# A change to a kernel

A Trainium2 kernel in raw Bass. Each change is traced through the code before it is run; then its result is given, and at the end why.

## The inputs

From the reference program:

~~~python
D_MODEL = 1024
BATCH = 1
SEQ = 256
DEPTH = 2
N_BRANCH = 5
BRANCH_W = D_MODEL // 4
HG_HEADS = 4
HG_DK = BRANCH_W // HG_HEADS
HG_CHUNK = 64
CONF_K = 31
SC_K = 3
AT_HEADS = 4
AT_KV_HEADS = 2
AT_HD = BRANCH_W // AT_HEADS
AT_BLOCK = 128
AT_WINDOW = 128
REL_BUCKETS = 32
REL_MAX_DIST = 128
MEM_LEN = 256
MEM_HEADS = 4
MEM_HD = BRANCH_W // MEM_HEADS
EPS = 1e-6
IN_COLS = (
    BRANCH_W, BRANCH_W, BRANCH_W, BRANCH_W, BRANCH_W,
    BRANCH_W, BRANCH_W, BRANCH_W,
    BRANCH_W, BRANCH_W, BRANCH_W, BRANCH_W,
    BRANCH_W, AT_KV_HEADS * AT_HD, AT_KV_HEADS * AT_HD, BRANCH_W,
    BRANCH_W, BRANCH_W,
)
IN_WIDTH = sum(IN_COLS)
F32 = jnp.float32
HEAD_DIM = 64
ROPE_THETA = 10000.0
Q_BLOCK = 128
LN_EPS = 1e-5
NSA_HEADS = 8
NSA_KV_HEADS = 2
NSA_GROUP = NSA_HEADS // NSA_KV_HEADS
CMP_BLOCK = 32
CMP_STRIDE = 16
CMP_HIDDEN = 2 * HEAD_DIM
SLC_BLOCK = 64
SLC_TOPN = 16
WINDOW = 512
FORCE_BONUS = 1.0e4
MOBA_HEADS = 8
MOBA_BLOCK = 256
MOBA_TOPK = 3
SB_HEADS = 16
def setup_inputs(seed=0):
    out = dict(first_inputs(seed))
    for name, value in second_inputs(seed + 1).items():
        if name != "x":
            out[name + "_2"] = value
    return out
def setup_inputs(seed=0):
    import zlib
    import numpy as np
    out = dict(_drawn_inputs(seed))
    spreads = {}
    factors = {'conf_ln_b': 4.198,
     'attn_sink': 50.099,
     'mem_norm': 4.721,
     'nsa_cmp_pos_k_2': 64.0,
     'nsa_cmp_pos_v_2': 42.163,
     'moe_b_grp_2': 21.747,
     'moe_b_rt_2': 25.899,
     'hg_lb_logits': 2.794,
     'conf_dw_b': 4.245,
     'conf_ln_g': 3.189,
     'hg_onorm': 2.695,
     'rel_bias': 3.022}
    for name, (base, spread) in spreads.items():
        noise = np.random.default_rng([zlib.crc32(name.encode()), seed]).standard_normal(out[name].shape)
        drawn = base * np.exp(spread * noise) if base else spread * noise
        out[name] = jnp.asarray(drawn.astype(out[name].dtype))
    for name, factor in factors.items():
        out[name] = (out[name] * factor).astype(out[name].dtype)
    return out
~~~

## The kernel

This version passes the check below. Parts that the changes do not touch are left out, as marked.

~~~python
import math
from contextlib import ExitStack
import numpy as np
import concourse.bass as bass
from concourse import mybir
F32 = mybir.dt.float32
F32R = mybir.dt.float32r
I32 = mybir.dt.int32
U32 = mybir.dt.uint32
ALU = mybir.AluOpType
ACT = mybir.ActivationFunctionType
AX_X = mybir.AxisListType.X
# ... lines 13 to 16 left out
RING = 3
# ... lines 18 to 39 left out
def build(nc, io, out_dram, stop=None):
    x_d, mem_d = io["x"], io["mem"]
    DEPTH, D = io["norm_pre"].shape
    S = x_d.shape[1]
    M = mem_d.shape[1]
    W = io["conf_ln_g"].shape[1]
    CONF_K, SC_K = io["conf_dw_w"].shape[1], io["sc_w"].shape[1]
    NBR = io["w_gate"].shape[1]
    AT_HEADS = io["attn_sink"].shape[1]
    REL_BUCKETS = io["rel_bias"].shape[0]
    T, KT, CT = S // P, D // P, W // P
    HD = 64
# ... lines 52 to 57 left out
    with ctx:
        sb = lambda name, shape, dt=F32: ctx.enter_context(nc.sbuf_tensor(name, shape, dt))
        sem = lambda name: ctx.enter_context(nc.semaphore(name))
# ... lines 61 to 76 left out
        early = sb("early", [P, 9 * P + T * S])
        ident, mean64 = early[:, 0:P], early[:, P:2 * P]
        dmask = early[:, 2 * P:9 * P].rearrange("p (i n) -> p i n", i=7)
        causal = early[:, 9 * P:9 * P + T * S].rearrange("p (t n) -> p t n", t=T)
        ones = sb("ones", [P, P])
        meanW = sb("meanW", [P, P])
# ... lines 83 to 103 left out
        rwH, rwL = (sb(name, [P, KT, io["moe_b_grp_2"].shape[1] + io["moe_w_gate_2"].shape[1]], F32R)
                    for name in ("rwH", "rwL"))
        n_exp = io["moe_w_gate_2"].shape[1]
# ... lines 107 to 114 left out
        ones_row = ones[:, 0:1].to_broadcast([P, S])
        banks = [ctx.enter_context(nc.psum_tensor(f"bank{i}", [P, 512], F32)) for i in range(8)]
        N_EXP, HID = io["moe_w_gate_2"].shape[1], io["moe_w_gate_2"].shape[3]
        N_GRP = io["moe_b_grp_2"].shape[1]
        GE = N_EXP // N_GRP
        NL = N_GRP + N_EXP
        CMP_BLOCK = io["nsa_cmp_pos_k_2"].shape[1]
# ... lines 122 to 169 left out
        filled = [sem(f"bank{i}_filled") for i in range(8)]
# ... lines 171 to 174 left out
        consts_made, rstd_ready, normed, memL_ready, tanh_ready, fe_ready, lnf_ready = map(
            sem, ("consts_made", "rstd_ready", "normed", "memL_ready", "tanh_ready", "fe_ready", "lnf_ready"))
# ... lines 177 to 196 left out
        items = {}
        turn = [0]
        def open_bank(pe, key, hold=False):
            b = turn[0]
            while b in held:
                b = (b + 1) % 8
            turn[0] = (b + 1) % 8
            if uses[b]:
                pe.wait_ge(emptied[b], uses[b])
            uses[b] += 1
            items[key] = (b, uses[b])
            if hold:
                held.add(b)
            return banks[b]
        def fills(key):
            held.discard(items[key][0])
            splits_by[key] = len(splits)
            return filled[items[key][0]], 1
        def filled_at(key):
            return filled[items[key][0]], items[key][1]
        def empties(key):
            return emptied[items[key][0]], 1
# ... lines 219 to 237 left out
            n = len(splits)
            splits.append(len(chunks))
            chunks.append((parts, last_item, n, width))
            pe.wait_ge(split_ready, n + 1)
            return wH[:, n % 2, :], wL[:, n % 2, :]
        def rows8(w, c0, n, at=0):
            return (at, n, w[:, c0:c0 + n].rearrange("(k p) n -> p k n", p=P))
        PROWS, n_plain = {}, 0
        for l in range(DEPTH):
            for name, n in (("npre", KT // CT), ("nmem", KT // CT), ("dw", CONF_K), ("dwb", 1), ("lng", 1), ("lnb", 1),
                            ("scw", SC_K), ("lb", 2), ("onorm", 1)):
                PROWS[name, l] = n_plain
                n_plain += n
        n_rows = n_plain + CMP_BLOCK // 2
        assert n_rows <= P and io["param_rows"].shape[0] == n_rows
        def pcol(name, j, r=0):
            return PC[:, j, PROWS[name] + r:PROWS[name] + r + 1]
        rel_d = nc.dram_tensor("rel_spread", (AT_HEADS, P, 512), F32, kind="Internal")
        block = ctx.enter_context(nc.Block())
        AKV = 13
        BR_HG, BR_CF, BR_SC, BR_AT, BR_MEM = range(5)
        ORDER = (BR_SC, BR_HG, BR_MEM, BR_AT, BR_CF)
        PRE = ("cb", "ca", "cz")
        FILL = (("sc", "sv"), ("sb",), ("sz", "mq"), ("mk",), ("mv", "mz"), ("aq",), ("ak",), ("az",),
                ("hz",))
        COL = dict(hq=0, hf=1, hb=2, hi=3, hz=4, ca=5, cb=6, cz=7, sb=8, sc=9, sv=10, sz=11, aq=12, az=14, mq=15,
                   mz=16)
        GATE_SEQ = [(n, j) for n in ORDER for j in range(NCH)]
        LEVELS = [128, 64, 32, 16, 8, 4, 2, 1, 0]
        ASTEPS = 2 * HEADS + 2
        TAPS = [(j, k) for j in range(CT) for k in range(CONF_K)]
        MEAN_AT, VAR_AT, CONF_AT = 7, 10, 12
        TAP_PLAN = [1] * (len(LEVELS) - 1) + [2] * ASTEPS
        TAP_PLAN += [-(-(len(TAPS) - sum(TAP_PLAN)) // MEAN_AT)] * MEAN_AT
        head_slot = lambda h: h // 2 + 2 * (h % 2)
        SOFT = [(kind, 2 * a + b) for a in range(NSA_H // 2) for kind in ("slc", "win") for b in range(2)]
        SOFT += [("moba", h) for h in range(MOBA_H)]
        comb = rt[:, 0:2 * N_EXP].rearrange("p (t e) -> p t e", t=T)
        def out_key(i):
            kind, h = SOFT[i]
            return ("fo", h // 2 + (NSA_H // 2 if kind == "moba" else 0))
        last_soft = {out_key(i): i for i in range(len(SOFT))}
        n_late = 4
        SHARED = (0, 3, 4)
        down_done, pads_made = map(sem, ("down_done", "pads_made"))
        n_x = 2 if stop == "block1" else 4 if stop == "moe0" else 2 + 2 * DEPTH
        @block.tensor
# ... lines 285 to 290 stand in the diff
                    if (first, second)[t] is not None:
                        eng.wait_ge((first, second)[t], nth(pe, (first, second)[t]))
                    for i in range(KT // 2):
                        for k in range(2):
                            last = nc.tensor.transpose(open_[i][:, k * S + t * P:k * S + (t + 1) * P],
                                                       src[:, t, (2 * i + k) * P:(2 * i + k + 1) * P], ident)
                        if t == T - 1:
                            last.then_inc(*fills((tag, i)))
            def transposed(tag):
                return [emptied_at((tag, i)) for i in range(KT // 2)]
            def columns(key, parts, token_major=False, width=CW, arrivals=None):
                w_h, w_l = (a.rearrange("p (k n) -> p k n", k=KT) for a in next_split(eng, parts, key, width))
                ps = open_bank(eng, key)
                for m in range(2):
                    for k in range(KT):
                        if arrivals and m == 0 and k % 2 == 0:
                            eng.wait_ge(*arrivals[k // 2])
                        if token_major:
                            terms = [(h[:, k, m * P:(m + 1) * P], w[:, k, 0:width])
                                     for h, w in ((hH, w_h), (hH, w_l), (hL, w_h))]
                        else:
                            terms = [(w[:, k, m * P:(m + 1) * P], h[:, k, :])
                                     for w, h in ((w_h, hH), (w_h, hL), (w_l, hH))]
                        for i, (a, b) in enumerate(terms):
                            last = mm(ps[:, m * CW:m * CW + (width if token_major else S)], a, b,
                                      start=k == 0 and i == 0, stop=k == KT - 1 and i == 2)
                last.then_inc(*fills(key))
            def keys_values(key_k, key_v, parts):
                w_h, w_l = (a.rearrange("p (k n) -> p k n", k=KT) for a in next_split(eng, parts, key_v))
                ps = open_bank(eng, key_k)
                for k in range(KT):
                    for i, (w, h) in enumerate(((w_h, hH), (w_h, hL), (w_l, hH))):
                        last = mm(ps[:, 0:S], w[:, k, 0:P], h[:, k, :], start=k == 0 and i == 0,
                                  stop=k == KT - 1 and i == 2)
                last.then_inc(*fills(key_k))
                ps = open_bank(eng, key_v)
                for m in range(T):
                    for k in range(KT):
                        for i, (h, w) in enumerate(((hH, w_h), (hH, w_l), (hL, w_h))):
                            last = mm(ps[:, m * CW:m * CW + P], h[:, k, m * P:(m + 1) * P], w[:, k, P:2 * P],
                                      start=k == 0 and i == 0, stop=k == KT - 1 and i == 2)
                last.then_inc(*fills(key_v))
            def memory_columns(key, parts, token_major):
                w = next_chunk(eng, parts, key).rearrange("p (k n) -> p k n", k=KT)
                ps = open_bank(eng, key)
                for m in range(2):
                    for k in range(KT):
                        a, b = (MT[:, k, m * P:(m + 1) * P], w[:, k, :]) if token_major else \
# ... lines 339 to 344 stand in the diff
            for j in range(CT):
                last = nc.tensor.transpose(ps[:, j * P:j * P + n_rows], PR[0:n_rows, j * P:(j + 1) * P],
# ... lines 347 to 353 stand in the diff
                        eng.wait_ge(memL_ready, nth(pe, memL_ready))
                        memory_columns((key, l), [rows8(w_kv, 0, W)], False)
                    elif key == "mv":
                        memory_columns((key, l), [rows8(w_kv, W, W)], True)
                    elif key == "ak":
                        keys_values(("ak", l), ("av", l), [rows8(w_in, c0, W)])
                    else:
                        columns((key, l), [rows8(w_in, COL[key] * W, W)], key == "hi", arrivals=arrivals)
                def gate(g):
                    n, j = GATE_SEQ[g]
                    columns(("gate", l, g), [rows8(io["w_gate"][l, n], j * CW, CW)])
                def level(i):
                    eng.wait_ge(level_ops, nth(pe, level_ops))
                    K_, Q_ = KL[i % 2], QL[i % 2]
                    both = [open_bank(eng, ("lev", l, i, par)) for par in range(2)]
                    for hh in range(2):
                        for q in range(2):
                            if LEVELS[i] == P:
                                s0, t0 = (P, 0) if q == 0 else (0, P)
                            else:
                                s0 = t0 = q * P
                            o = hh * S
                            for par in range(2):
                                r0 = par * HD
                                last = mm(both[par][:, (2 * hh + q) * P:(2 * hh + q + 1) * P],
                                          K_[r0:r0 + HD, o + s0:o + s0 + P], Q_[r0:r0 + HD, o + t0:o + t0 + P],
                                          start=True, stop=True)
                                if hh == 1 and q == 1:
                                    last.then_inc(*fills(("lev", l, i, par)))
                def att_qk(i):
                    kind, h = ("mem", i) if i < HEADS else ("win", i - HEADS)
                    if i == 0:
                        eng.wait_ge(*emptied_at(("mk", l)))
                        eng.wait_ge(*emptied_at(("mq", l)))
                    if i == HEADS:
                        eng.wait_ge(*emptied_at(("aq", l)))
                        eng.wait_ge(*emptied_at(("ak", l)))
                    ct = h // 2
                    q_, k_ = (mq, mk) if kind == "mem" else (aq, akd)
                    kt = ct if kind == "mem" else h // (AT_HEADS // 2)
                    both = [open_bank(eng, ("qk", l, i + a)) for a in range(2)]
                    for t in range(T):
                        for a in range(2):
                            r0 = a * HD
                            last = mm(both[a][:, t * S:(t + 1) * S],
                                      q_[r0:r0 + HD, ct * S + t * P:ct * S + (t + 1) * P],
                                      k_[r0:r0 + HD, kt * S:(kt + 1) * S], start=True, stop=True)
                            if t == T - 1:
                                last.then_inc(*fills(("qk", l, i + a)))
                def att_transpose(i):
                    eng.wait_ge(probs_ready, nth(pe, probs_ready))
                    key = ("pt", l, i)
                    ps = open_bank(eng, key)
                    for s in range(T):
                        for t in range(T):
                            last = nc.tensor.transpose(ps[:, s * S + t * P:s * S + (t + 1) * P],
                                                       L[:, i % 2, t, s * P:(s + 1) * P], ident)
                    last.then_inc(*fills(key))
                def att_pv(i):
# ... lines 413 to 415 left out
                    ps = open_bank(eng, key, hold=True) if h == 0 else banks[items[key][0]]
# ... lines 417 to 422 left out
                    for s in range(T):
                        for a in range(2):
                            v_ = MV[:, s, (h + a) * HD:(h + a + 1) * HD] if i < HEADS else \
                                AV[:, s, ct * HD:(ct + 1) * HD]
                            last = mm(ps[a * HD:(a + 1) * HD, ct * S:(ct + 1) * S], v_, PT[:, a, s, :],
# ... lines 428 to 446 left out
                ps = open_bank(eng, key)
                for ct in range(HEADS // 2):
                    for s in range(T):
                        for h in (2 * ct, 2 * ct + 1):
                            r0 = (h % 2) * HD
                            rhs = SC[:, head_slot(h), 1:4:2, :] if s == 0 else SC[:, head_slot(h), 0:3:2, :]
                            last = mm(ps[r0:r0 + HD, ct * S:(ct + 1) * S], HV[:, s, h * HD:(h + 1) * HD], rhs,
                                      start=s == 0, stop=s == T - 1)
                last.then_inc(*fills(key))
                if l == 0:
                    eng.wait_ge(rel_loaded, 32)
                    eng.wait_ge(consts_made, nth(pe, consts_made))
                    for h in range(AT_HEADS):
                        ps = open_bank(eng, ("rel", h))
                        mm(ps[:, :], relrow[0:REL_BUCKETS + 1, h:h + 1].to_broadcast([REL_BUCKETS + 1, P]), reltab,
                           start=True, stop=True).then_inc(*fills(("rel", h)))
                for i in range(ASTEPS):
# ... lines 464 to 467 left out
                    if i == 1:
                        eng.wait_ge(*emptied_at(("ho", l)))
                        key = ("hms", l)
                        ps = open_bank(eng, key)
                        mm(ps[:, :], mean64, KL[0], start=True, stop=True).then_inc(*fills(key))
# ... lines 473 to 477 left out
                for n in ORDER:
                    if n in (BR_MEM, BR_AT):
                        eng.wait_ge(*emptied_at(("pv", l, (BR_MEM, BR_AT).index(n))))
                    else:
                        eng.wait_ge(y_ready, nth(pe, y_ready))
                    b = l * NBR + g // NCH
                    eng.wait_ge(branch_loaded[b % 2], 16 * (b // 2 + 1))
                    wb = wb_slots[b % 2].rearrange("p (k n) -> p k n", k=CT)
                    for j in range(NCH):
                        key = ("br", l, g)
                        ps = open_bank(eng, key)
                        for m in range(2):
                            for k in range(CT):
                                last = mm(ps[:, m * S:(m + 1) * S], wb[:, k, (2 * j + m) * P:(2 * j + m + 1) * P],
                                          YT[:, n, k, :], start=k == 0, stop=k == CT - 1)
                        last.then_inc(*fills(key))
                        g += 1
                        if g + GSLOTS - 1 < len(GATE_SEQ):
                            gate(g + GSLOTS - 1)
                        if g == MEAN_AT:
                            eng.wait_ge(conv_ready, nth(pe, conv_ready))
                            key = ("cmean", l)
                            ps = open_bank(eng, key)
                            for j in range(CT):
                                last = mm(ps[:, 0:S], meanW[:, :], convc[:, j * S:(j + 1) * S], start=j == 0, stop=j == CT - 1)
                            last.then_inc(*fills(key))
                        if g == VAR_AT:
                            eng.wait_ge(cf_sq, nth(pe, cf_sq))
                            key = ("cvar", l)
                            ps = open_bank(eng, key)
                            for j in range(CT):
                                last = mm(ps[:, 0:S], meanW[:, :], QL[0][:, j * S:(j + 1) * S], start=j == 0,
                                          stop=j == CT - 1)
                            last.then_inc(*fills(key))
                for j in range(NCH):
                    columns(("out", l, j), [rows8(io["w_out"][l], j * CW, CW)], True,
                            arrivals=[(merged, nth(pe, merged)) for _ in range(NCH)] if j == 0 else None)
            if stop == "block1":
                return
            w_ab = io["ab_w_in_2"][0]
            HW_ = 2 * HD
            o_kc, o_vc, o_ks, o_vs, o_kw, o_vw = (NSA_H * HD + KV * HD * i for i in range(6))
            o_ga = NSA_H * HD + 6 * KV * HD
            o_qm = o_ga + 3 * NSA_H
            o_km, o_vm = o_qm + MOBA_H * HD, o_qm + 2 * MOBA_H * HD
            def turned(i):
                if i == 0:
                    eng.wait_ge(late_loaded, 16 * n_late)
                eng.wait_ge(*emptied_at(("rope", i)))
# ... lines 527 to 532 stand in the diff
            columns(("rope", 0), [rows8(w_ab, o_kc, CW)], arrivals=transposed(("xT", 0)))
            columns("ga", [rows8(w_ab, o_ga, 3 * NSA_H)], True, 3 * NSA_H)
            ropes = {1: 0, 2: CW, 3: o_ks, 4: o_kw, 5: o_qm, 6: o_qm + CW, 7: o_km, 8: o_km + CW}
            def compress(c):
                w1 = next_chunk(eng, [(0, None, io[("nsa_cmp_w1_k_2", "nsa_cmp_w1_v_2")[c]][0]
                                       .rearrange("(j p) n -> p j n", p=P))], ("cmp", c))
                w1 = w1.rearrange("p (j n) -> p j n", n=P)
                src = (KKc, VVc)[c].rearrange("p (h t) -> p h t", h=KV)
                if c == 0:
                    eng.wait_ge(roped, 1)
                else:
                    eng.wait_ge(*emptied_at(("rope", 0)))
                ps = open_bank(eng, ("cmp", c))
                nj = CMP_BLOCK // 2
                for j in range(nj):
                    mm(ps[:, 0:KV * NC_], w1[:, j, :],
                       src[:, :, 2 * j:2 * j + CMP_STRIDE * (NC_ - 1) + 1:CMP_STRIDE], start=j == 0, stop=j == nj - 1)
                for j in range(nj):
                    last = mm(ps[:, 32:33], w1[:, j, :], PC[:, c, n_plain + j:n_plain + j + 1],
                              start=j == 0, stop=j == nj - 1)
                last.then_inc(*fills(("cmp", c)))
            def second_layer(c):
                eng.wait_ge(gelu_done, nth(pe, gelu_done))
                if c == 0:
                    ps = open_bank(eng, "kcc")
                    mm(ps[:, 0:KV * NC_], w2k, gk[:, 0:KV * NC_], start=True, stop=True).then_inc(*fills("kcc"))
                else:
                    ps = open_bank(eng, "vcc")
                    for h in range(KV):
                        last = mm(ps[:, h * HD:(h + 1) * HD], GV[:, h * P:(h + 1) * P], w2v, start=True, stop=True)
                    last.then_inc(*fills("vcc"))
            for i, c0 in ropes.items():
                if i in SHARED:
                    keys_values(("rope", i), ("v", i), [rows8(w_ab, c0, CW)])
                else:
                    columns(("rope", i), [rows8(w_ab, c0, CW)])
                turned(i - 1)
                if i in (5, 6):
                    compress(i - 5)
                elif i in (7, 8):
                    second_layer(i - 7)
            for c in range(2):
                columns(("vm", c), [rows8(w_ab, o_vm + c * CW, CW)], True)
                if c == 0:
                    turned(len(ropes))
            eng.wait_ge(*emptied_at("kcc"))
            eng.wait_ge(roped, len(ropes) + 1)
            for par in range(2):
                ps = open_bank(eng, ("cl", par))
                r0 = par * HD
                for g in range(NSA_H // 2):
                    for t in range(T):
                        c = (2 * g + t) * 16
                        kv = g // 2
                        last = mm(ps[:, c:c + NC_], QA[r0:r0 + HD, g * S + t * P:g * S + (t + 1) * P],
                                  kcc[r0:r0 + HD, kv * NC_:(kv + 1) * NC_], start=True, stop=True)
                last.then_inc(*fills(("cl", par)))
            def full_qk(i):
# ... lines 591 to 595 left out
                both = [open_bank(eng, ("fq", i + b)) for b in range(2)]
                for t in range(T):
                    n = (t + 1) * P
                    for b in range(2):
                        r0 = b * HD
                        mm(both[b][:, t * S:t * S + n], q_[r0:r0 + HD, ct * S + t * P:ct * S + (t + 1) * P],
                           k_[r0:r0 + HD, kt * S:kt * S + n], start=True, stop=False)
                    for b in range(2):
                        last = mm(both[b][:, t * S + t * P:t * S + n], ident, causal[:, 0, 0:P], start=False, stop=True)
                        if t == T - 1:
                            last.then_inc(*fills(("fq", i + b)))
            def full_transpose(i):
                eng.wait_ge(probs_ready, nth(pe, probs_ready))
                a = att[i % 4].rearrange("p (t n) -> p t n", t=T)
                ps = open_bank(eng, ("fp", i))
                for s, t in ((0, 0), (0, 1), (1, 1)):
                    last = nc.tensor.transpose(ps[:, s * S + t * P:s * S + (t + 1) * P], a[:, t, s * P:(s + 1) * P],
                                               ident)
                last.then_inc(*fills(("fp", i)))
            def full_pv(i):
                kind, h = SOFT[i]
                pair = h // 2
                key = out_key(i)
                first = key not in items
                ps = open_bank(eng, key, hold=True) if first else banks[items[key][0]]
                if first and kind != "moba":
                    mm(ps[:, 0:S], VBD[:, (pair // 2) * S + (pair % 2) * P:(pair // 2) * S + (pair % 2 + 1) * P],
                       PCT[:, (pair // 2) * S:(pair // 2 + 1) * S], start=True, stop=False, skip_group_check=True)
                for b in range(2):
                    eng.wait_ge(*emptied_at(("fp", i + b)))
                for s in range(T):
                    for b in range(2):
                        if kind == "moba":
                            v_ = VM[:, s, (h + b) * HD:(h + b + 1) * HD]
                        else:
                            o = (HW_ if kind == "win" else 0) + (h // (NSA_H // KV)) * HD
                            v_ = VSW[:, s, o:o + HD]
                        last = mm(ps[b * HD:(b + 1) * HD, s * P:S], v_, attT[(i + b) % 4][:, s, s * P:S],
                                  start=kind == "moba" and s == 0, stop=s == T - 1, skip_group_check=True)
                if last_soft[key] == i + 1:
                    last.then_inc(*fills(key))
            for i in range(0, len(SOFT) + 4, 2):
                if i < len(SOFT):
                    full_qk(i)
                if i == 2:
                    eng.wait_ge(cl_ready, nth(pe, cl_ready))
                    ps = open_bank(eng, "pct")
                    for t in range(T):
                        for kv in range(KV):
                            last = nc.tensor.transpose(ps[:, kv * S + t * P:kv * S + (t + 1) * P],
                                                       LC[:, (t * KV + kv) * P:(t * KV + kv + 1) * P], ident)
                    last.then_inc(*fills("pct"))
                if 2 <= i < len(SOFT) + 2:
                    full_transpose(i - 2)
                    full_transpose(i - 1)
                if i == 4:
                    eng.wait_ge(*emptied_at("pct"))
                    eng.wait_ge(*emptied_at(("vm", 1)))
                    eng.wait_ge(*emptied_at("vcc"))
                if i >= 4:
                    full_pv(i - 4)
            for j in range(NCH):
# ... lines 658 to 663 stand in the diff
                for t in range(T):
                    for k in range(KT):
                        if t == 0 and k % 2 == 0:
                            eng.wait_ge(*transposed(("mT", l))[k // 2])
                        for i, (a, b) in enumerate(((hH, rwH), (hH, rwL), (hL, rwH))):
                            last = mm(ps[:, t * 32:t * 32 + NL], a[:, k, t * P:(t + 1) * P], b[:, k, :],
                                      start=k == 0 and i == 0, stop=k == KT - 1 and i == 2)
                last.then_inc(*fills(("rt", l)))
                wg, wu, wd = (io[n][l] for n in ("moe_w_gate_2", "moe_w_up_2", "moe_w_down_2"))
                acc = {}
                def up(e):
                    columns(("g", l, e), [rows8(wg[e], 0, HID)])
                    columns(("u", l, e), [rows8(wu[e], 0, HID)])
                def down(e):
                    end = ("acc", l, T - 1, 1) if e == N_EXP - 1 else ("down", l, e)
                    w_h, w_l = (a.rearrange("p (k n) -> p k n", k=CT) for a in next_split(
                        eng, [(0, None, wd[e].rearrange("(k p) n -> p k n", p=P))], end))
                    eng.wait_ge(h_ready, nth(pe, h_ready))
                    for t in range(T):
                        for half in range(2):
                            key = ("acc", l, t, half)
                            if e == 0:
                                acc[key] = open_bank(eng, key, hold=True)
                            for k in range(CT):
                                for i, (a, w) in enumerate(((0, w_h), (0, w_l), (1, w_h))):
                                    last = mm(acc[key][:, :], hidR[:, e % 2, a, k * S + t * P:k * S + (t + 1) * P],
                                              w[:, k, half * 512:(half + 1) * 512],
                                              start=e == 0 and k == 0 and i == 0,
                                              stop=e == N_EXP - 1 and k == CT - 1 and i == 2)
                            if e == N_EXP - 1:
                                last.then_inc(*fills(key))
                    if e < N_EXP - 1:
                        last.then_inc(down_done, 1)
                        ends[end] = down_done, own(down_done)
                up(0)
                columns(("g", l, 1), [rows8(wg[1], 0, HID)])
                eng.wait_ge(combine_ready, nth(pe, combine_ready))
                ps = open_bank(eng, ("ct", l))
                for t in range(T):
                    last = nc.tensor.transpose(ps[0:N_EXP, t * P:(t + 1) * P], comb[:, t, :], ident)
                last.then_inc(*fills(("ct", l)))
                columns(("u", l, 1), [rows8(wu[1], 0, HID)])
                eng.wait_ge(com_split, nth(pe, com_split))
                for e in range(0, N_EXP, 2):
                    ps = open_bank(eng, ("cb", l, "moe", e))
                    for a in range(2):
                        row = identR[:, e + a:e + a + 1].to_broadcast([N_EXP, P])
                        mm(ps[:, a * S:(a + 1) * S], row, comR[:, 0, :], start=True, stop=False)
                        last = mm(ps[:, a * S:(a + 1) * S], row, comR[:, 1, :], start=False, stop=True)
                    last.then_inc(*fills(("cb", l, "moe", e)))
                for e in range(N_EXP):
                    down(e)
                    if e + 2 < N_EXP:
                        up(e + 2)
            moe(0)
# ... lines 719 to 724 stand in the diff
                columns(("sk", c), [rows8(w_sb, D + c * CW, CW)])
            for c in range(NCH):
                columns(("sv2", c), [rows8(w_sb, 2 * D + c * CW, CW)], True)
            def sb_qk(h):
                ct = h // 2
                if h % 4 == 0:
                    eng.wait_ge(*emptied_at(("sq", h // 4)))
                    eng.wait_ge(*emptied_at(("sk", h // 4)))
                both = [open_bank(eng, ("sz2", h + a)) for a in range(2)]
                for s in range(T):
                    for a in range(2):
                        r0 = a * HD
                        last = mm(both[a][:, s * S:(s + 1) * S], SKT[r0:r0 + HD, ct * S + s * P:ct * S + (s + 1) * P],
                                  SQT[r0:r0 + HD, ct * S:(ct + 1) * S], start=True, stop=True)
                        if s == T - 1:
                            last.then_inc(*fills(("sz2", h + a)))
            def sb_cum(h):
                eng.wait_ge(sp_ready, nth(pe, sp_ready))
                sp = spb[h % 4]
                ps = open_bank(eng, ("sc2", h))
                mm(ps[:, 0:S], tri, sp[:, 0:S], start=True, stop=False)
                mm(ps[:, 0:S], ones[:, :], sp[:, S:2 * S], start=False, stop=True)
                mm(ps[:, S:2 * S], tri, sp[:, S:2 * S], start=True, stop=True).then_inc(*fills(("sc2", h)))
            def sb_pv(h):
                for a in range(2):
                    eng.wait_ge(w_ready, nth(pe, w_ready))
                if h % 4 == 0:
                    eng.wait_ge(*emptied_at(("sv2", h // 4)))
                key = ("so", h // 2)
                ps = open_bank(eng, key)
                for s in range(T):
                    for a in range(2):
                        last = mm(ps[a * HD:(a + 1) * HD, 0:S], SV_[:, s, (h + a) * HD:(h + a + 1) * HD],
                                  sbw[(h + a) % 8][:, s * S:(s + 1) * S], start=s == 0, stop=s == T - 1)
                last.then_inc(*fills(key))
            for i in range(0, SB_H + 4, 2):
                if i < SB_H:
                    sb_qk(i)
                if 2 <= i < SB_H + 2:
                    sb_cum(i - 2)
                    sb_cum(i - 1)
                if i >= 4:
                    sb_pv(i - 4)
            for j in range(NCH):
                columns(("mix", 1, j), [rows8(io["sb_w_out_2"][0], j * CW, CW)], True,
                        arrivals=[(out_split, KT + 2 * i + 2) for i in range(KT // 2)] if j == 0 else None)
            moe(1)
        @block.sync
        def _(sp):
            sp.wait_ge(x_loaded, 16)
            for i, (parts, _, _, _) in enumerate(chunks):
                if i >= RING:
                    _, last_item, n, _ = chunks[i - RING]
# ... lines 778 to 781 left out
                for at, n, src in parts:
                    dst = ring[:, i % RING, :].rearrange("p (k n) -> p k n", k=src.shape[1])
# ... lines 784 to 791 left out
        def _(eng):
            po = {}
            g = nc.gpsimd
            for m, value in ((ones[:, :], 1.0), (meanW[:, :], 1.0 / W), (cst[:, 0:1], EPS), (cst[:, 1:2], 1.0),
# ... lines 796 to 798 left out
            g.memset(relrow[REL_BUCKETS:REL_BUCKETS + 1, :], 1.0).then_inc(consts_made, 1)
# ... lines 800 to 836 left out
            for i in range(2 * DEPTH):
# ... lines 838 to 842 left out
                for a in range(2):
                    eng.dma_start(gain[:, a, :], io[f"ln_{kind}_{'gb'[a]}_2"][l].partition_broadcast(P))\
                        .then_inc(gain_loaded, 16)
        @block.scalar
        def _(eng):
# ... lines 848 to 853 left out
            eng.dma_start(early[:, :], io["const_early"]).then_inc(early_loaded, 16)
# ... lines 855 to 865 left out
            def copy_out(key, dst, width=512, scale=1.0, part=P):
                eng.wait_ge(*filled_at(key))
                ps = banks[items[key][0]]
                act(dst, ps[0:part, 0:width], ACT.Copy, scale=scale).then_inc(*empties(key))
# ... lines 870 to 886 left out
            eng.wait_ge(consts_made, nth(ac, consts_made))
            tiles = lambda a: a.rearrange("p (t a) s -> p t (a s)", t=T)
            for l in range(DEPTH):
# ... lines 890 to 892 left out
                if l == 0:
                    eng.wait_ge(*filled_at("params"))
                    ps = banks[items["params"][0]]
                    act(PC[:, :, 0:n_rows], ps[:, 0:CT * P].rearrange("p (j r) -> p j r", j=CT)[:, :, 0:n_rows],
                        ACT.Copy).then_inc(*empties("params"))
# ... lines 898 to 904 left out
                for d_, key in enumerate(("hf", "hb")):
                    eng.wait_ge(*filled_at((key, l)))
                    ps = banks[items[(key, l)][0]]
                    act(E2[:, d_, :], ps[:, :], ACT.Tanh, scale=0.5).then_inc(*empties((key, l)))
# ... lines 909 to 914 left out
                def projected(key):
# ... lines 916 to 918 left out
                    elif key == "cb":
                        eng.wait_ge(*filled_at((key, l)))
                        ps = banks[items[(key, l)][0]]
                        act(convc, ps[:, :], ACT.Tanh, scale=0.5).then_inc(*empties((key, l)))
                    elif key == "ak":
# ... lines 924 to 929 left out
                        ins.then_inc(*empties(("ak", l)))
                        eng.wait_ge(*filled_at(("av", l)))
                        ps = banks[items[("av", l)][0]]
                        act(AV[:, :, :], ps[:, :].rearrange("p (t n) -> p t n", t=T)[:, :, 0:2 * HD],
                            ACT.Copy).then_inc(*empties(("av", l)))
# ... lines 935 to 937 left out
                def gate(g):
# ... lines 939 to 946 left out
                    act(gates[:, n % GSLOTS, :], ps[:, :], ACT.Tanh, scale=0.5).then_inc(*empties(("gate", l, g)))
# ... lines 948 to 980 left out
                act(KL[0], ps[:, :], ACT.Square).then_inc(*empties(("ho", l)))
# ... lines 982 to 985 left out
                for i in range(ASTEPS):
                    if i < 2 * HEADS:
# ... lines 988 to 1000 left out
                        if i < HEADS:
                            ins.then_inc(*empties(("qk", l, i)))
# ... lines 1003 to 1007 left out
                    if i == 1:
# ... lines 1009 to 1011 left out
                        act(KL[0], ps[:, :], ACT.Ln, bias=cst[:, 0:1]).then_inc(*empties(("hms", l)))
# ... lines 1013 to 1027 left out
                act(QL[0][:, 0:S], ps[:, 0:S], ACT.Ln, bias=cst[:, 0:1]).then_inc(*empties(("cvar", l)))
# ... lines 1029 to 1039 left out
                for j in range(NCH):
# ... lines 1041 to 1049 left out
                    ins.then_inc(*empties(("out", l, j)))
# ... lines 1051 to 1089 left out
            ins.then_inc(*empties(("rope", 0)))
            eng.wait_ge(*filled_at("ga"))
            ps = banks[items["ga"][0]]
            act(GA, ps[:, :].rearrange("p (t n) -> p t n", t=T)[:, :, 0:3 * NSA_H], ACT.Tanh, scale=0.5).then_inc(*empties("ga"))
# ... lines 1094 to 1101 left out
            def spread_values():
# ... lines 1103 to 1110 left out
                ins.then_inc(*empties("vcc"))
            for i in range(1, 9):
# ... lines 1113 to 1116 left out
                if i in SHARED:
                    eng.wait_ge(*filled_at(("v", i)))
                    ps = banks[items[("v", i)][0]]
                    act(VSW[:, :, (i - 3) * P:(i - 2) * P], ps[:, :].rearrange("p (t n) -> p t n", t=T)[:, :, 0:P],
                        ACT.Copy).then_inc(*empties(("v", i)))
# ... lines 1122 to 1127 left out
            for c in range(2):
                eng.wait_ge(*filled_at(("vm", c)))
                ps = banks[items[("vm", c)][0]]
                act(VM[:, :, c * CW:(c + 1) * CW], ps[:, :].rearrange("p (t n) -> p t n", t=T), ACT.Copy).then_inc(*empties(("vm", c)))
            def soft_exps(i):
# ... lines 1133 to 1140 left out
                ins.then_inc(*empties(("fq", i)))
            for i in range(len(SOFT) + 3):
# ... lines 1143 to 1150 left out
                if 2 <= i < len(SOFT) + 2:
# ... lines 1152 to 1156 left out
                    act(dst[:, S + P:2 * S], ps[:, S + P:2 * S], ACT.Copy).then_inc(*empties(("fp", i - 2)))
# ... lines 1158 to 1195 left out
            for c in range(NCH):
                eng.wait_ge(*filled_at(("sv2", c)))
                ps = banks[items[("sv2", c)][0]]
                act(SV_[:, :, c * CW:(c + 1) * CW], ps[:, :].rearrange("p (t n) -> p t n", t=T), ACT.Copy).then_inc(*empties(("sv2", c)))
# ... lines 1200 to 1222 left out
        def _(eng):
# ... lines 1224 to 1226 left out
            def split_for(key, ahead=1):
                upto = min(len(splits), (splits_by[key] if key else 0) + ahead)
                for n in range(done_splits[0], upto):
                    _, _, _, width = chunks[splits[n]]
# ... lines 1231 to 1239 left out
            def low_parts(tag, name=None, l=0):
                for i in range(KT // 2):
# ... lines 1242 to 1250 left out
                    ins.then_inc(*empties((tag, i)))
# ... lines 1252 to 1266 left out
            def silu_bank(key, dst):
# ... lines 1268 to 1272 left out
                stt(dst, dst, 1.0, ps[:, :], ALU.add, ALU.mult).then_inc(*empties(key))
            flat = lambda a: a.rearrange("p c n -> p (c n)")
            eng.wait_ge(x_loaded, 16)
            eng.wait_ge(consts_made, nth(ve, consts_made))
# ... lines 1277 to 1312 left out
            for l in range(DEPTH):
# ... lines 1314 to 1340 left out
                def projected(key):
# ... lines 1342 to 1345 left out
                    elif key == "ca":
# ... lines 1347 to 1349 left out
                        tt(convs[:, :, CONF_K // 2:CONF_K // 2 + S], tiles3(ps[:, :]), tiles3(convc),
                           ALU.mult).then_inc(*empties((key, l)))
                        split_for((key, l))
                        eng.wait_ge(*emptied_at((key, l)))
                    elif key == "sv":
# ... lines 1355 to 1359 left out
                        tt(scw[:, :, 1:1 + S], tiles3(ps[:, :]), tiles3(sct), ALU.mult).then_inc(*empties((key, l)))
# ... lines 1361 to 1427 left out
                def level_scores(i):
                    h = LEVELS[i]
                    for par in range(2):
# ... lines 1431 to 1443 left out
                        ins.then_inc(*empties(("lev", l, i, par)))
                        split_for(("lev", l, i, par))
                        eng.wait_ge(*emptied_at(("lev", l, i, par)))
                def softmax_front(i):
# ... lines 1448 to 1454 left out
                    if i >= HEADS:
                        tt(Lx, ps[:, :].rearrange("p (t n) -> p t n", t=T), relb[:, i - HEADS], ALU.add).then_inc(*empties(("qk", l, i)))
# ... lines 1457 to 1498 left out
                for i in range(ASTEPS):
# ... lines 1500 to 1515 left out
                    if i in (HEADS + 1, 2 * HEADS + 1):
# ... lines 1517 to 1521 left out
                        stt(y, y, 0.5, ps[:, :], ALU.mult, ALU.mult).then_inc(*empties(("pv", l, a)))
# ... lines 1523 to 1525 left out
                def conformer_centre():
# ... lines 1527 to 1529 left out
                    tt(cc, cc, ps[:, 0:S].unsqueeze(1).to_broadcast([P, CT, S]), ALU.subtract)\
                        .then_inc(*empties(("cmean", l)))
# ... lines 1532 to 1550 left out
                for g, (n, j) in enumerate(GATE_SEQ):
# ... lines 1552 to 1565 left out
                    stt(dst if first else tmp, gs, 1.0, ps[:, :], ALU.add, ALU.mult).then_inc(*empties(("br", l, g)))
# ... lines 1567 to 1590 left out
            def layer_norm(sources, n):
                for key, t0, t1, c0, c1 in sources:
# ... lines 1593 to 1597 left out
                    stt(b, a, ALPHA, src, ALU.mult, ALU.add).then_inc(*empties(key))
# ... lines 1599 to 1657 left out
            def gelu(c):
# ... lines 1659 to 1665 left out
                ts(u, ps[:, 0:n], cmpb[:, c:c + 1], None, ALU.add).then_inc(*empties(("cmp", c)))
# ... lines 1667 to 1687 left out
            for i, dst in enumerate(dsts):
# ... lines 1689 to 1699 left out
                tt(part(spare), part(ps), sin.unsqueeze(1).to_broadcast([P, nc_, S]), ALU.mult).then_inc(*empties(("rot", i)))
# ... lines 1701 to 1746 left out
            for par in range(2):
# ... lines 1748 to 1757 left out
                ins.then_inc(*empties(("cl", par)))
# ... lines 1759 to 1792 left out
            def moe(l):
# ... lines 1794 to 1819 left out
                tt(R, ps[:, 0:64].rearrange("p (t n) -> p t n", t=T)[:, :, 0:NL],
                            rbias[:, l, :].unsqueeze(1).to_broadcast([P, T, NL]), ALU.add).then_inc(*empties(("rt", l)))
# ... lines 1822 to 1862 left out
                if l == 0:
                    v.tensor_copy(identR[:, :], ident[0:N_EXP, 0:N_EXP]).then_inc(ve_done, 1)
# ... lines 1865 to 1868 left out
                for e in range(N_EXP):
# ... lines 1870 to 1875 left out
                    stt(h, h, 1.0, ps[:, :], ALU.add, ALU.mult).then_inc(*empties(("g", l, e)))
# ... lines 1877 to 1881 left out
                    tt(h, h, ps[:, :], ALU.mult).then_inc(*empties(("u", l, e)))
# ... lines 1883 to 1900 left out
            for i in range(SB_H + 3):
                if i >= 3:
# ... lines 1903 to 1906 left out
                    tt(sbw[h % 8], sbw[h % 8], ps[:, :], ALU.subtract).then_inc(*empties(("sc2", h)))
                    split_for(("sc2", h))
                    eng.wait_ge(*emptied_at(("sc2", h)))
                if i < SB_H:
# ... lines 1911 to 1914 left out
                    tt(a, ps[:, :].rearrange("p (t n) -> p t n", t=T), sbmask, ALU.add).then_inc(*empties(("sz2", i)))
# ... lines 1916 to 1928 left out
def shape_constants(HD, T, S, N_BUCKETS, CMP_BLOCK, CMP_STRIDE, N_EXP):
# ... lines 1930 to 1932 left out
    early = [p == c, (p // HD == c // HD) / HD]
    early += [p // (1 << i) == c // (1 << i) for i in range(7)]
    early += [np.where(P * t + p[:, :, None] >= q, 0.0, NEG)]
# ... lines 1936 to 1947 left out
    return flat(early), flat(late), rel.astype(np.float32)
# ... lines 1949 to 1954 left out
def packed(inputs):
    arrays = {name: np.ascontiguousarray(inputs[name]) for name in _INS}
    D, W = arrays["x"].shape[2], arrays["conf_ln_g"].shape[1]
    rows = []
    for l in range(arrays["norm_pre"].shape[0]):
        rows += [arrays["norm_pre"][l].reshape(-1, W), arrays["mem_norm"][l].reshape(-1, W), arrays["conf_dw_w"][l],
                 arrays["conf_dw_b"][l:l + 1], arrays["conf_ln_g"][l:l + 1], arrays["conf_ln_b"][l:l + 1],
                 arrays["sc_w"][l], arrays["hg_lb_logits"][l],
                 np.tile(arrays["hg_onorm"][l:l + 1], (1, W // arrays["hg_onorm"].shape[1]))]
# ... lines 1964 to 1967 left out
    router = np.concatenate([grp, rt.transpose(0, 2, 1, 3).reshape(grp.shape[0], D, -1)], 2)
    router = router.reshape(router.shape[0], D // P, P, -1).transpose(2, 0, 1, 3)
    arrays["late_weights"] = np.concatenate([k, k, v, router.reshape(P, -1)], 1)
    arrays["router_bias"] = np.concatenate([arrays["moe_b_grp_2"],
                                            arrays["moe_b_rt_2"].reshape(grp.shape[0], -1)], 1).reshape(-1)
    HD, S, n_exp = arrays["hg_onorm"].shape[1], arrays["x"].shape[1], arrays["moe_w_gate_2"].shape[1]
    c = shape_constants(HD, S // P, S, arrays["rel_bias"].shape[0], arrays["nsa_cmp_pos_k_2"].shape[1], 16, n_exp)
    arrays["const_early"], arrays["const_late"], arrays["const_rel"] = c
    return {k: np.ascontiguousarray(a) for k, a in arrays.items()}
def kernel(**inputs):
# ... lines 1978 to 1981 left out
    for name, a in packed(inputs).items():
        arrays[f"in_{name}"] = a
        io[name] = nc.dram_tensor(f"in_{name}", a.shape, mybir.dt.from_np(a.dtype), kind="ExternalInput").ap()
    out = nc.dram_tensor("out", inputs["x"].shape, F32, kind="ExternalOutput").ap()
# ... lines 1986 to 1988 left out
~~~

## The check

Each version is built for the chip and then run in the instruction-level simulator with its race detector on. The run must end, and the outputs must be finite and agree with the reference within bounds. A version can fail by a data race, a semaphore race, a deadlock, NaN or inf, wrong values, a read of memory that it has not written, or a refusal by the build. The simulator fills memory that was never written with NaN and refuses most reads of bytes that still belong to an earlier tile. The race detector takes semaphore waits and drains, with what follows from them, as order. Queue order serves between TensorE's matmuls and transposes, except in the row-tile case below; on another engine it does not order a compute instruction's write after an earlier compute instruction's read, whatever the distance. It also counts as data races, when nothing orders them, two engines on one PSUM bank and 32-partition quadrant, reads included; two matmuls from different row tiles of one tiling mode into one bank and quadrant; and two Pool instructions in which different Q7 cores both read or both write the same 16 partitions, the cores being counted from each operand's start partition. A wait on an engine's compute instruction covers its earlier compute instructions. Most reads of SBUF or PSUM bytes last written under another tensor's name are refused, padding included.

## Change 1, to the kernel above

~~~diff
--- before.py
+++ after.py
@@ -285,6 +285,15 @@
         def _(eng):
             pe = {}
             mm = nc.tensor.matmul
+            warmed = [0]
+            def keep_busy(n, a, b):
+                key = ("busy", warmed[0])
+                warmed[0] += 1
+                ps = open_bank(eng, key)
+                for _ in range(n - 1):
+                    last = mm(ps[:, 0:b.shape[1]], a, b, start=True, stop=True)
+                last.then_inc(filled[items[key][0]], 1)
+                mm(ps[:, 0:b.shape[1]], a, b, start=True, stop=True).then_inc(*empties(key))
             def transposes(tag, src, first=None, second=None):
                 open_ = [open_bank(eng, (tag, i), hold=True) for i in range(KT // 2)]
                 for t in range(T):
@@ -339,6 +348,8 @@
                             (w[:, k, m * P:(m + 1) * P], MT[:, k, :])
                         last = mm(ps[:, m * CW:(m + 1) * CW], a, b, start=k == 0, stop=k == KT - 1)
                 last.then_inc(*fills(key))
+            eng.wait_ge(consts_made, 1)
+            keep_busy(40, ones[:, :], meanW[:, :])
             eng.wait_ge(small_loaded, 16)
             eng.wait_ge(early_loaded, 16)
             ps = open_bank(eng, "params")
@@ -347,7 +358,11 @@
                                            ident[0:n_rows, 0:n_rows])
             last.then_inc(*fills("params"))
             for l in range(DEPTH):
+                if l:
+                    keep_busy(9, ident, early[:, 0:512])
                 transposes(("hT", l), XN, half_normed, normed)
+                if l == 0:
+                    keep_busy(5, ident, early[:, 0:512])
                 def project(key, arrivals=None):
                     w_in, w_kv, c0 = io["w_in"][l], io["w_mem_kv"][l], AKV * W
                     if key == "mk":
@@ -527,6 +542,7 @@
                 ps = open_bank(eng, ("rot", i))
                 n = S if i in SHARED else 2 * S
                 mm(ps[:, 0:n], rot, raw[i % 2][:, 0:n], start=True, stop=True).then_inc(*fills(("rot", i)))
+            keep_busy(5, ident, early[:, 0:512])
             eng.wait_ge(x_ready, nth(pe, x_ready))
             eng.wait_ge(x_half, nth(pe, x_half))
             transposes(("xT", 0), X, x_half, x_ready)
@@ -658,6 +674,7 @@
                 columns(("mix", 0, j), [rows8(io["ab_w_out_2"][0], j * CW, CW)], True,
                         arrivals=[(out_split, 2 * i + 2) for i in range(KT // 2)] if j == 0 else None)
             def moe(l):
+                keep_busy(5, ident, early[:, 0:512])
                 transposes(("mT", l), X, x_half, x_ready)
                 eng.wait_ge(rw_split, nth(pe, rw_split))
                 ps = open_bank(eng, ("rt", l))
@@ -719,6 +736,7 @@
             if stop == "moe0":
                 return
             w_sb = io["sb_w_in_2"][0]
+            keep_busy(6, ident, early[:, 0:512])
             transposes(("xT", 1), X, x_half, x_ready)
             for c in range(NCH):
                 columns(("sq", c), [rows8(w_sb, c * CW, CW)], arrivals=transposed(("xT", 1)) if c == 0 else None)
~~~

### Trace

1. The diff, hunk by hunk.
- Hunk 1 adds `keep_busy(n, a, b)` on TensorE. It opens one bank, issues n-1 matmuls, adds 1 to `filled[b]`, issues one more matmul and adds 1 to `emptied[b]`. Keys are `("busy", k)`.
- Hunk 2 adds `wait_ge(consts_made, 1)` and 40 matmuls of `ones` by `meanW` (128 columns) before "params".
- Hunk 3 adds 9 matmuls of `ident` by `early[:, 0:512]` before hT for l=1, and 5 after hT for l=0.
- Hunk 4 adds 5 before xT 0. Hunk 5 adds 5 at the start of each `moe`. Hunk 6 adds 6 before xT 1.

2. Does the bank bookkeeping stay balanced? `open_bank` does `uses[b] += 1` and sets `items[key] = (b, uses[b])`. A real item raises `filled[b]` once through `fills` and `emptied[b]` once through its reader. The busy item raises each once too, both from TensorE. For bank 0 on the first trip: `uses` is 0, so there is no wait. Then `uses` = 1, matmul 39 takes `filled[0]` to 1 and matmul 40 takes `emptied[0]` to 1. The next opener of bank 0 waits for `emptied[0] >= 1`, which is met by matmul 40. Its own `filled_at` is 2, so its reader cannot be released by the busy increment. The counts agree for every later occupant.

3. `fills(key)` also does `held.discard` and `splits_by[key] = len(splits)`. The busy path skips both. It opens without `hold=True`, so nothing needs discarding, and no printed `split_for` takes a busy key. No chunk is created, so `splits` and the ring order are unchanged.

4. Can two increments of `emptied[b]` be unordered, now that TensorE and ScalarE/VectorE both raise it? The busy item first passes `pe.wait_ge(emptied[b], uses[b])`, so the earlier reader's increment is in before matmul n is issued. The following reader waits for the next `filled[b]`, whose matmul comes after TensorE waited on the busy `emptied`. Every increment is therefore chained to the one before. Where `uses[b]` is 0 there is no earlier increment. No semaphore race follows.

5. Does the final matmul, issued after `filled` has risen, collide with a reader? No instruction waits on the busy `filled` value as its own item, and readers of the former item finished before `emptied` allowed the open. Later readers wait for a higher `filled`, which is behind the wait on `emptied`. All n matmuls use the full 128x128 array into one bank. The PSUM page of the Trainium skill says matmuls start and complete in program order, so these same-tile rewrites are ordered.

6. First operands. Pool does `memset` of `ones[:, :]`, `meanW[:, :]` and the rest of the tuple, then `g.memset(relrow[...]).then_inc(consts_made, 1)`. A wait on that last instruction covers the earlier ones. The wait uses the literal 1, not `nth`, so the later `nth(pe, consts_made)` is not advanced and does not ask for a second increment that never comes. Pool shows no wait ahead of these memsets; lines 796 to 798 are left out, inside that statement. Both operands are fully written fp32 [128,128], and both already serve as stationary operands elsewhere.

7. Other operands. `early` has 9*128 + 2*256 = 1664 columns and is filled by one DMA from `const_early`, also 1664 columns. `wait_ge(early_loaded, 16)` stands before "params", and every use of `early` by `keep_busy` comes after it. Columns 0:512 are `ident`, `mean64` and two `dmask` planes: finite values, with NEG only in `causal` from column 1152. A 512-column fp32 result is 2 KiB, exactly one bank. `b.shape[1]` is 512, and 128 for `meanW`.

8. Is 0:512 of `early` rewritten later, say as scratch under `dmask`? The printed lines show one writer, the DMA. `ident` is still used in `full_transpose`, and `causal` in `full_qk`. Lines 83 to 103 and 107 to 114 and much of VectorE are left out, so reuse of the `dmask` planes cannot be excluded from print, but nothing printed does it.

9. Rotation at the start, by hand: busy 0 takes bank 0, params bank 1, hT banks 2 to 5, the second busy bank 6, the first projection bank 7, the second bank 0 (busy, already emptied), the third bank 1 (params), the next ones 2 to 5. Could one of these wait on something produced later? The copy of params into PC waits only on "params" among printed lines. Projections take hH and hL, which come from the hT banks and carry `arrivals`. So those banks empty without needing later TensorE work. Whether line 351's neighbourhood passes `arrivals` to the first projection is not printed. The eighth open after the second busy item reuses the busy bank and the ninth the first projection's, the same distance of eight as without the change.

10. Rotation at the other insertions. Each busy open lies at a phase start, where the banks that come round belong to earlier work, already issued. For l=1 those are `("out", 0, j)` and the last branches; the `merged` arrivals need the branches. For moe(0) they are mix banks and attention banks read before `out_split`. For xT 1 they include the four `acc` banks, released from `held` by `fills` at e = N_EXP-1 and emptied by `layer_norm`, whose result X the transposes need anyway.

11. Do the busy opens then starve `transposes`, which holds four banks? One busy bank plus four held leaves three, and the busy bank frees itself as soon as its own matmuls finish. Afterwards the whole rotation is merely shifted modulo 8, including the skipping of `held` banks in moe and `full_pv`. No cycle appears.

12. Stale `has_written` bits: busy matmuls set bits on the whole bank. Later items begin with `start=True` on the columns they accumulate (`acc` with e == 0, `full_pv` on its first matmul), which clears them; fp32 transposes are single writes already made into reused banks. Values are unaffected.

13. Weighing. No certain fault was found. The riskiest new access is TensorE's read of `early[:, 0:512]` in the late phases. Its first write is closed by `eng.wait_ge(early_loaded, 16)`, and a later rewrite is seen nowhere in print. Bank reuse is closed by `pe.wait_ge(emptied[b], uses[b])` together with `.then_inc(*empties(key))`. The forecast is that this version will pass, with hidden reuse of the `dmask` columns as the main remaining risk.

Verdict before the run: it passes the check (chance of passing: 88 in 100).

### Result

The version passed the check. It also gave the right result on a Trainium2 chip.

## Why change 1 passed

A near version deadlocked:

~~~text
DeadlockException: Deadlock detected!
simulate(): machine quiescent with 11 timeline(s) still parked — deadlock:
  Core 0: DVE waits for ACT, ACT waits for PE, PE waits for DVE.
  Core 0: DVE is stuck at I-13689 (TensorScalarPtr, kernel.py:1340): bank0_emptied (Sem108) is 1 and must be >= 2. ACT I-12321 (Activation, kernel.py:925) would add 1, but ACT is stuck at it; 53 more instructions would add to it.
  Core 0: ACT is stuck at I-12321 (Activation, kernel.py:925): bank0_filled (Sem100) is 1 and must be >= 2. PE I-491 (Matmult, kernel.py:303) would add 1, but comes 211 instructions after I-274, where PE is stuck; 52 more instructions would add to it.
[cut]
~~~

From that version to this one:

~~~diff
--- before.py
+++ after.py
@@ -291,7 +291,8 @@
                 warmed[0] += 1
                 ps = open_bank(eng, key)
-                for _ in range(n):
+                for _ in range(n - 1):
                     last = mm(ps[:, 0:b.shape[1]], a, b, start=True, stop=True)
-                last.then_inc(*empties(key))
+                last.then_inc(filled[items[key][0]], 1)
+                mm(ps[:, 0:b.shape[1]], a, b, start=True, stop=True).then_inc(*empties(key))
             def transposes(tag, src, first=None, second=None):
                 open_ = [open_bank(eng, (tag, i), hold=True) for i in range(KT // 2)]
~~~

The place most easily broken is the count of a bank's uses. `open_bank` does `uses[b] += 1` and stores `items[key] = (b, uses[b])`. From that one number come both the reader's wait on `filled[b]` and the next opener's wait on `emptied[b]`, so every occupant must raise both semaphores exactly once. This rule comes from the code.

The near version's `keep_busy` raised only `emptied`. Its first item counted as use 1 of bank 0 and left `bank0_filled` at 0. The item with use 2 then raised it only to 1 while its reader asked for 2. The message shows this state: ACT's Tanh into `E2` for "hf" or "hb" (line 925 of the near version, which is line 908 of the first kernel plus 17 added lines) is stuck because `bank0_filled` "is 1 and must be >= 2", although `bank0_emptied` is 1, from the busy item. DVE waits for ACT to empty the bank. PE is stuck at I-274 and waits for DVE, likely on `split_ready`; the message does not name that semaphore.

In this version `last.then_inc(filled[items[key][0]], 1)` supplies the missing increment, and the n-th matmul, now issued after it, carries `empties(key)`. Order holds too: `pe.wait_ge(emptied[b], uses[b])` keeps the busy matmuls behind the former reader, and the next reader waits for a later `filled` value.

The trace in hindsight. The forecast was right. Step 2 decided it: 39 matmuls then `filled[0]` at 1, a 40th then `emptied[0]` at 1, and the next item of bank 0 asking for 2.

Step 12 is false where it says "busy matmuls set bits on the whole bank": the first call streams `meanW`, so it leaves bits set on 128 of 512 columns; only calls with a 512-column operand cover the bank. Its conclusion stands through `start=True`.

Step 8 left reuse of the `dmask` columns to unprinted lines, and step 9 guessed that projections directly follow the second busy item and left their `arrivals` open. The pass settles that no deadlock follows and that no rewrite of those columns races with the added reads.

To carry over. When a filler item is put into a rotation whose waits are computed from one use counter, check that it raises every semaphore indexed by that counter, including one that nobody reads for the filler itself.
